# A change to a kernel

A Trainium2 kernel in Tile. Each change is traced through the code before it is run; then its result is given, and at the end why.

## The inputs

From the reference program:

~~~python
D_MODEL = 1024
BATCH = 1
SEQ = 1024
DEPTH = 1
EPS = 1e-6
N_BRANCH = 3
BRANCH_WIDTH = D_MODEL // 2
GLA_HEADS = 4
GLA_DV = BRANCH_WIDTH // GLA_HEADS
GLA_DK = GLA_DV // 2
GLA_RANK = 16
GLA_TAU = 16.0
GLA_CHUNK = 16
GLA_QK = GLA_HEADS * GLA_DK
GLA_V = GLA_HEADS * GLA_DV
SC_WIDTH = BRANCH_WIDTH
CONV_K = 3
DIL_PATTERNS = ((128, 1), (512, 4), (2048, 16))
DIL_GROUPS = len(DIL_PATTERNS)
DIL_HEADS = 4
DIL_HD = BRANCH_WIDTH // DIL_HEADS
DIL_W = DIL_GROUPS * DIL_HEADS * DIL_HD
DIL_BLOCK = 128
ROPE_THETA = 10000.0
D_FF = 2816
IN_SIZES = (GLA_QK, GLA_QK, GLA_V, GLA_V, GLA_RANK,
            SC_WIDTH, SC_WIDTH, SC_WIDTH,
            DIL_W, DIL_W, DIL_W)
IN_COLS = sum(IN_SIZES)
kernel_name = "hybrid_gated_gla_shortconv_dilated_attn"
_drawn_inputs = setup_inputs
def setup_inputs(seed: int = 0) -> dict:
    key = jax.random.key(seed)
    ks = jax.random.split(key, 24)
    f32 = jnp.float32
    def nrm(k, shape, scale):
        return jax.random.normal(k, shape, f32) * scale
    def gain(k, shape):
        return 1.0 + 0.02 * jax.random.normal(k, shape, f32)
    x = jax.random.normal(ks[0], (BATCH, SEQ, D_MODEL), f32)
    offset = jax.random.randint(ks[1], (BATCH, 1), 0, 4096, dtype=jnp.int32)
    positions = (offset + jnp.arange(SEQ, dtype=jnp.int32)[None, :]).astype(jnp.int32)
    return {
        "x": x,
        "positions": positions,
        "w_in": nrm(ks[2], (DEPTH, D_MODEL, IN_COLS), D_MODEL ** -0.5),
        "w_alpha_up": nrm(ks[3], (DEPTH, GLA_RANK, GLA_QK), GLA_RANK ** -0.5),
        "b_alpha": nrm(ks[4], (DEPTH, GLA_QK), 0.1),
        "gla_norm_g": gain(ks[5], (DEPTH, GLA_DV)),
        "sc_conv_w": nrm(ks[6], (DEPTH, CONV_K, SC_WIDTH), CONV_K ** -0.5),
        "w_gate": nrm(ks[7], (DEPTH, D_MODEL, N_BRANCH * D_MODEL), D_MODEL ** -0.5),
        "b_gate": nrm(ks[8], (DEPTH, N_BRANCH * D_MODEL), 0.02),
        "w_branch": nrm(ks[9], (DEPTH, N_BRANCH, BRANCH_WIDTH, D_MODEL), BRANCH_WIDTH ** -0.5),
        "w_mix_out": nrm(ks[10], (DEPTH, D_MODEL, D_MODEL), D_MODEL ** -0.5),
        "pre_mix_g": gain(ks[11], (DEPTH, D_MODEL)),
        "post_mix_g": gain(ks[12], (DEPTH, D_MODEL)),
        "pre_ffn_g": gain(ks[13], (DEPTH, D_MODEL)),
        "post_ffn_g": gain(ks[14], (DEPTH, D_MODEL)),
        "w_ff_gate": nrm(ks[15], (DEPTH, D_MODEL, D_FF), D_MODEL ** -0.5),
        "w_ff_up": nrm(ks[16], (DEPTH, D_MODEL, D_FF), D_MODEL ** -0.5),
        "ff_conv_w": nrm(ks[17], (DEPTH, CONV_K, D_FF), CONV_K ** -0.5),
        "ff_conv_b": nrm(ks[18], (DEPTH, D_FF), 0.02),
        "w_ff_down": nrm(ks[19], (DEPTH, D_FF, D_MODEL), D_FF ** -0.5),
    }
def setup_inputs(seed=0):
    import zlib
    import numpy as np
    out = dict(_drawn_inputs(seed))
    spreads = {}
    factors = {'b_alpha': 3.052,
     'gla_norm_g': 5.73,
     'b_gate': 8.0,
     'post_mix_g': 3.507,
     'pre_ffn_g': 3.299,
     'post_ffn_g': 4.964,
     'ff_conv_b': 4.892}
    for name, (base, spread) in spreads.items():
        noise = np.random.default_rng([zlib.crc32(name.encode()), seed]).standard_normal(out[name].shape)
        drawn = base * np.exp(spread * noise) if base else spread * noise
        out[name] = __import__('jax').numpy.asarray(drawn.astype(out[name].dtype))
    for name, factor in factors.items():
        out[name] = (out[name] * factor).astype(out[name].dtype)
    return out
~~~

## The kernel

This version passes the check below. Parts that the changes do not touch are left out, as marked.

~~~python
import math
from contextlib import ExitStack, nullcontext
import numpy as np
import concourse.bass as bass
from concourse import mybir
from concourse._compat import with_exitstack
F32 = mybir.dt.float32
F32R = mybir.dt.float32r
I32 = mybir.dt.int32
U8 = mybir.dt.uint8
AF = mybir.ActivationFunctionType
OP = mybir.AluOpType
T = 1024
D = 1024
FF = 2816
EPS = 1e-6
HD = 128
SCALE = HD ** -0.5
THETA = 10000.0
IN_COLS = 7696
COL_GQ, COL_GK, COL_GV, COL_GO, COL_A = 0, 256, 512, 1024, 1536
COL_SB, COL_SC, COL_SX = 1552, 2064, 2576
COL_DQ, COL_DK, COL_DV = 3088, 4624, 6160
NEG = -1.0e30
K_ID, K_MA, K_M2, K_INV = 0, 128, 384, 512
K_ALL = 513
M_ID, M_LV = 0, 128
M_ALL = 128 + 7 * 64
C_BG, C_SW, C_FW, C_FB, C_BA = 0, 24, 36, 102, 124
C_ALL = 126
# ... lines 31 to 48 left out
def two_pi_parts():
    parts, rest = [], 2.0 * math.pi
    for _ in range(5):
        e = math.floor(math.log2(rest))
        q = 2.0 ** (e - 5)
        v = math.floor(rest / q) * q
        parts.append(v)
        rest -= v
    parts.append(rest)
    return parts
@with_exitstack
def trunk(ctx: ExitStack, tc, x, positions, w_in, w_alpha_up, b_alpha, gla_norm_g, sc_conv_w,
# ... lines 61 to 63 left out
    V, S, G, PE = nc.vector, nc.scalar, nc.gpsimd, nc.tensor
    main = ctx.enter_context(tc.tile_pool(name="main", bufs=1))
    rawp = ctx.enter_context(tc.tile_pool(name="raw", bufs=3))
    wp = ctx.enter_context(tc.tile_pool(name="wp", bufs=2))
    sm = ctx.enter_context(tc.tile_pool(name="sm", bufs=2))
    psum = ctx.enter_context(tc.tile_pool(name="psum", bufs=1, space=bass.MemoryType.PSUM))
    dram = ctx.enter_context(tc.tile_pool(name="dram", bufs=1, space=bass.MemoryType.DRAM))
    def pt(tag, name):
        return psum.tile([128, 512], F32, name=name, tag=tag,
                         bufs={"g": 4, "s": 2, "t": 1, "o": 1}[tag])
    def slot(tag, shape, dt=F32, name=None):
        return main.tile(shape, dt, name=name or tag, tag=tag)
    d_sig = dram.tile([3 * D, T], F32, name="d_sig")
    d_ysc = dram.tile([512, T], F32, name="d_ysc")
    d_qk = dram.tile([2, 1536, T], F32, name="d_qk")
    d_gqk = dram.tile([512, T], F32, name="d_gqk")
    d_go = dram.tile([8, 128, 512], F32, name="d_go")
    d_v = dram.tile([3, T, 512], F32, name="d_v")
    d_x1 = dram.tile([T, D], F32, name="d_x1")
    d_act = dram.tile([FF, T], F32, name="d_act")
    d_st = [dram.tile([48, 128], F32, name=f"d_st{i}") for i in range(4)]
    d_c = [dram.tile([3, T], F32, name=f"d_c{i}") for i in range(4)]
    cst = main.tile([128, K_ALL], F32, name="cst")
    nc.sync.dma_start(cst[:, :128], const[:, :128])
    ident = cst[:, K_ID:K_ID + 128]
    maskA = cst[:, K_MA:K_MA + 256]
    mask2 = cst[:, K_M2:K_M2 + 128]
    mk = main.tile([128, M_ALL], U8, name="mk")
    identm = mk[:, :128]
    def row_bcast(dst, src, n, off=0):
        nc.sync.dma_start(dst, bass.AP(tensor=src.tensor, offset=src.offset + off, ap=[[0, 128], [1, n]]))
    x2 = x.rearrange("b t d -> (b t) d")
    out2 = out.rearrange("b t d -> (b t) d")
    w_in2 = w_in.rearrange("l r c -> (l r) c")
    w_gate2 = w_gate.rearrange("l r c -> (l r) c")
    w_br2 = w_branch.rearrange("l b r c -> (l b r) c")
    w_mix2 = w_mix_out.rearrange("l r c -> (l r) c")
    w_fg2 = w_ff_gate.rearrange("l r c -> (l r) c")
    w_fu2 = w_ff_up.rearrange("l r c -> (l r) c")
    w_fd2 = w_ff_down.rearrange("l r c -> (l r) c")
    eps = main.tile([128, 1], F32, name="eps")
    V.memset(eps, EPS)
    S.activation(sm.tile([128, 1], F32, name="rq"), eps, AF.Sqrt)
    def rstd(ss, n, w=1):
        if w == 2:
            s1 = sm.tile([128, 1], F32, name="rs")
            V.tensor_tensor(s1, ss[:, :1], ss[:, 1:], op=OP.add)
            ss, w = s1, 1
        q = sm.tile([128, w], F32, name="rq")
        S.activation(q, ss, AF.Sqrt, bias=eps, scale=1.0 / n)
        v = sm.tile([128, w], F32, name="rv")
        V.tensor_scalar(v, ss, 1.0 / n, EPS, op0=OP.mult, op1=OP.add)
        r0 = sm.tile([128, w], F32, name="rr")
        V.reciprocal(r0, q)
        t = sm.tile([128, w], F32, name="rt")
# ... lines 119 to 124 left out
        r = sm.tile([128, w], F32, name="ro")
        V.tensor_tensor(r, r0, t, op=OP.mult)
        return r
    def split(h, l, src, eng=V):
        S.activation(h, src, AF.Copy)
        eng.tensor_tensor(l, src, h.bitcast(F32), op=OP.subtract)
    class W:
        pass
    def wload(aps, shape):
        raws = []
        for ap in aps:
            raws.append(rawp.tile([128, shape[0] // len(aps), shape[1]], F32, name="raw", tag="raw"))
            nc.sync.dma_start(raws[-1], ap)
        return raws
    def wunit(aps, shape, pool=None, raws=None, eng=V):
        u = W()
        a, n = shape
        if pool is None:
            u.h = wp.tile([128, a, n], F32R, name="wh", tag="wh")
            u.l = wp.tile([128, a, n], F32R, name="wl", tag="wl")
        else:
            u.h, u.l = pool
        step = a // len(aps)
        for i, ap in enumerate(aps):
            raw = raws[i] if raws else wload([ap], [step, n])[0]
            split(u.h[:, i * step:(i + 1) * step], u.l[:, i * step:(i + 1) * step], raw, eng)
        return u
    def cols_of(src, c0, n=256, k=8):
        v = src.rearrange("(k p) c -> p k c", p=128)
        h = k // 2
        return [v[:, :h, c0:c0 + n], v[:, h:k, c0:c0 + n]], [k, n]
    def wcols(src, c0, n=256, k=8):
        return wunit(*cols_of(src, c0, n, k))
    def gemm_row(ps, u, c0, kw, kx, xs, st, en):
        a, b = u.h[:, kw, c0:c0 + 128], u.l[:, kw, c0:c0 + 128]
        for h in range(2):
            PE.matmul(ps[h], a, xs[h][0][:, kx, :], start=st, stop=False)
        for h in range(2):
            PE.matmul(ps[h], a, xs[h][1][:, kx, :], start=False, stop=False)
        for h in range(2):
            PE.matmul(ps[h], b, xs[h][0][:, kx, :], start=False, stop=en)
    def gemm(wl_, c0, ks, xs, name):
        ps = [pt("g", f"{name}{h}") for h in range(2)]
        wh, wl = wl_
        nk = len(ks)
        for i, (kw, kx) in enumerate(ks):
            st, en = i == 0, i == nk - 1
            a = wh[:, kw, c0:c0 + 128]
            b = wl[:, kw, c0:c0 + 128]
            for h in range(2):
                PE.matmul(ps[h], a, xs[h][0][:, kx, :], start=st, stop=False)
# ... lines 176 to 180 left out
    def gemm_by_part(us, xs, name, n, out, tags=(["g"] * 4,) * 2):
        nc_ = 2 * len(us)
        for h in range(2):
            ps = [pt(tags[h][c], f"{name}{h}") for c in range(nc_)]
            for t in range(0, 512, n):
                ts = slice(t, t + n)
                for c in range(nc_):
                    u, cs = us[c // 2], slice(c % 2 * 128, c % 2 * 128 + 128)
                    for k in range(8):
                        PE.matmul(ps[c][:, ts], u.h[:, k, cs], xs[h][0][:, k, ts], start=k == 0, stop=False)
                        PE.matmul(ps[c][:, ts], u.h[:, k, cs], xs[h][1][:, k, ts], start=False, stop=False)
                        PE.matmul(ps[c][:, ts], u.l[:, k, cs], xs[h][0][:, k, ts], start=False, stop=k == 7)
                    if t + n == 512:
                        out(c, h, ps[c])
    K8 = [(k, k) for k in range(8)]
    def block_sums(B, scratch, Ts):
        f = lambda h, c, j, cs: B[h][c][:, 4 * j:4 * j + 4, cs].bitcast(F32)
        for q in range(2):
            cs = slice(q * 256, q * 256 + 256)
            f12, t1, f22, t4 = [scratch[:, i].rearrange("p (k t) -> p k t", k=4) for i in range(4)]
            out = lambda i: (Ts[i][:, 0, :, cs], Ts[i][:, 1, :, cs])
            G.tensor_tensor(f12, f(1, 0, 0, cs), f(1, 1, 0, cs), op=OP.add)
            G.tensor_tensor(f22, f(1, 0, 1, cs), f(1, 1, 1, cs), op=OP.add)
            V.tensor_tensor(t1, f12, f(0, 0, 0, cs), op=OP.subtract)
            V.tensor_tensor(t1, t1, f(0, 1, 0, cs), op=OP.subtract)
            split(*out(0), t1)
            G.tensor_tensor(f12, f22, f12, op=OP.subtract)
            V.tensor_tensor(f22, f22, t1, op=OP.subtract)
            split(*out(1), f22)
            V.tensor_tensor(t4, f(0, 0, 1, cs), f22, op=OP.subtract)
            G.tensor_tensor(t4, t4, f(0, 1, 1, cs), op=OP.add)
            split(*out(2), f12)
            split(*out(3), t4)
    def seven(src, c0, B, Ts, tmp, dst, use):
        v = src.rearrange("(k p) c -> p k c", p=128)
        r0, r1 = wload([v[:, :4, c0:c0 + 256], v[:, 4:, c0:c0 + 256]], [8, 256])
        A11, A21, A12, A22 = r0[:, :, :128], r0[:, :, 128:], r1[:, :, :128], r1[:, :, 128:]
        s1, s2 = [t.rearrange("p (k c) -> p k c", k=4) for t in tmp]
        sets = []
        for i in range(2):
            sets.append([wp.tile([128, 4, 4, 128], F32R, name=n, tag=n) for n in ("wh", "wl")])
        op = lambda i: (sets[i // 4][0][:, i % 4], sets[i // 4][1][:, i % 4])
        split(*op(0), A11)
        split(*op(1), A12)
        G.tensor_tensor(s1, A21, A22, op=OP.add)
        split(*op(2), s1)
        G.tensor_tensor(s2, s1, A11, op=OP.subtract)
        split(*op(3), s2)
        G.tensor_tensor(s1, A12, s2, op=OP.subtract)
        split(*op(4), s1)
        G.tensor_tensor(A21, A11, A21, op=OP.subtract)
        split(*op(5), A21)
        split(*op(6), A22)
        blk = lambda j, l: (B[l][0][:, 4 * j:4 * j + 4], B[l][1][:, 4 * j:4 * j + 4])
        tt = lambda i: (Ts[i][:, 0], Ts[i][:, 1])
        def prod(ps, a, b, first):
            for k in range(4):
                for n, (x, y) in enumerate(((0, 0), (0, 1), (1, 0))):
                    PE.matmul(ps, a[x][:, k], b[y][:, k], start=first and k == 0 and n == 0,
                              stop=k == 3 and n == 2, skip_group_check=not first)
        X, Y, Z = pt("g", "sX"), pt("s", "sY"), pt("g", "sZ")
        prod(X, op(0), blk(0, 0), True)
        last_product()
        c11 = dst(0, 0)
        S.activation(c11, X, AF.Copy)
        prod(Y, op(1), blk(1, 0), True)
        V.tensor_tensor(c11, c11, Y, op=OP.add)
        prod(Z, op(2), tt(0), True)
        c22 = dst(1, 1)
        S.activation(c22, Z, AF.Copy)
        prod(X, op(3), tt(1), False)
        c12 = dst(0, 1)
        S.activation(c12, X, AF.Copy)
        use(0, 0, c11)
        prod(Z, op(4), blk(1, 1), False)
        V.tensor_tensor(c12, c12, Z, op=OP.add)
        prod(X, op(5), tt(2), False)
        V.tensor_tensor(c22, c22, X, op=OP.add)
        use(0, 1, c12)
        use(1, 1, c22)
        def rest():
            prod(X, op(6), tt(3), False)
            use(1, 0, X)
        pending.append(rest)
    pending = []
    def last_product():
        while pending:
            pending.pop(0)()
    class Ring:
        def __init__(self, aps):
            self.aps, self.n = aps, 0
        def __call__(self, *_):
            self.n += 1
            return self.aps[(self.n - 1) % len(self.aps)]
    def halves_ring(tags=("t0", "t1", "t2")):
        ts = [slot(t, [128, 2, 512], name="ring") for t in tags]
        return Ring([t[:, i] for t in ts for i in range(2)])
    H = [[main.tile([128, 8, 512], F32R, name=f"H{h}{c}", tag=f"H{h}{c}") for c in "hl"] for h in range(2)]
    def to_channels(src, t, dst):
        hh, hl = dst[t // 4]
        c0 = (t % 4) * 128
        for q in range(2):
            p = pt("s", "tr")
            for k in range(4):
                PE.transpose(p[:, k * 128:(k + 1) * 128], src[:, (q * 4 + k) * 128:(q * 4 + k + 1) * 128], ident)
            pv = p.rearrange("p (k t) -> p k t", k=4)
            split(hh[:, q * 4:q * 4 + 4, c0:c0 + 128], hl[:, q * 4:q * 4 + 4, c0:c0 + 128], pv)
    xg = [slot("G0", [128, 4, D], name="xg0"), slot("G1", [128, 4, D], name="xg1")]
    xn = slot("G2", [128, 4, D], name="xn")
    junk = slot("t1", [128, D], name="junk")
    gpre = slot("t0", [128, T], name="gpre")
    grow = slot("t2", [1, D], name="grow")
    ones = sm.tile([1, 128], F32, name="ones", bufs=1)
    V.memset(ones, 1.0)
# ... lines 295 to 310 left out
    for t in range(8):
        xt = xg[t // 4][:, t % 4]
        parts = [slice(0, 512), slice(512, 1024)] if t == 0 else [slice(None)]
        ss = sm.tile([128, len(parts)], F32, name="ss")
# ... lines 315 to 333 left out
    cols = main.tile([128, C_ALL], F32, name="cols")
# ... lines 335 to 337 left out
    ggl = main.tile([128, 128], F32, name="ggl")
    row_bcast(ggl, gla_norm_g, 128)
    wup = main.tile([32, 256], F32, name="wup")
# ... lines 341 to 343 left out
    ring = halves_ring()
    TS = [slot(f"G{i}", [128, 2, 4, 512], F32R, name=f"T{i}") for i in range(4)]
    STMP = [fr[:, 3, :512], fr[:, 3, 512:]]
    def gate_out(dt):
        def use(i, l, c, to=None):
            d = dt + i
            o = to if to is not None else (ring() if (i, l) == (1, 0) else c)
            S.activation(o, c, AF.Sigmoid, bias=cols[:, C_BG + d:C_BG + d + 1])
            nc.sync.dma_start(d_sig[d * 128:(d + 1) * 128, l * 512:l * 512 + 512], o)
        return use
# ... lines 354 to 359 left out
        def use_c(i, l, c):
            if (i, l) == (1, 0):
                S.activation(cx[1][:, hs(0)], c, AF.Copy)
        def use_x(i, l, c, jp=jp):
            V.tensor_tensor(cx[i][:, hs(l)], cx[i][:, hs(l)], c, op=OP.mult)
            if (i, l) in ((0, 1), (1, 0)):
                j = 2 * jp + i
                w = [cols[:, C_SW + 4 * a + j:C_SW + 4 * a + j + 1] for a in range(3)]
                S.activation(y[i], cx[i], AF.Copy, scale=w[2])
                V.scalar_tensor_tensor(y[i][:, 1:], cx[i][:, :T - 1], w[1], y[i][:, 1:], op0=OP.mult, op1=OP.add)
                V.scalar_tensor_tensor(y[i][:, 2:], cx[i][:, :T - 2], w[0], y[i][:, 2:], op0=OP.mult, op1=OP.add)
        def use_b(i, l, c, jp=jp):
            V.tensor_tensor(y[i][:, hs(l)], y[i][:, hs(l)], c, op=OP.mult)
            r = (2 * jp + i) * 128
            nc.sync.dma_start(d_ysc[r:r + 128, hs(l)], y[i][:, hs(l)])
# ... lines 375 to 379 left out
    pos = rawp.tile([128, T], I32, name="pos", tag="raw")
# ... lines 381 to 383 left out
    MAGIC = 1.5 * 2.0 ** 23
# ... lines 385 to 388 left out
    PI = 3.14159265
    V.tensor_scalar(nn, ang, PI, -2.0 * math.pi, op0=OP.is_gt, op1=OP.mult)
    V.tensor_tensor(ang, ang, nn, op=OP.add)
    V.tensor_scalar(nn, ang, -PI, 2.0 * math.pi, op0=OP.is_lt, op1=OP.mult)
    V.tensor_tensor(ang, ang, nn, op=OP.add)
# ... lines 394 to 402 left out
    DIL = (1, 4, 16)
    SW = Ring([fr[:, 2, :512], fr[:, 2, 512:]])
# ... lines 405 to 423 left out
    def gla_out(w):
        def use(i, l, c):
            o = ring() if (i, l) == (1, 0) else c
            if w == 0 or o is not c:
                S.activation(o, c, AF.Copy, scale=0.125 if w == 0 else 1.0)
            r = (2 * w + i) * 128
            nc.sync.dma_start(d_gqk[r:r + 128, l * 512:l * 512 + 512], o)
        return use
    seven(w_in2, COL_GQ, H, TS, STMP, ring, gla_out(0))
    seven(w_in2, COL_GK, H, TS, STMP, ring, gla_out(1))
    vops = Ring([wp.tile([128, 2, 4, 256], F32R, name=n, tag=n) for n in ("wh", "wl", "wh", "wl")])
    vsrc = [fr[:, i].rearrange("p (k c) -> p k c", k=4) for i in range(4)]
    vsrc = Ring(vsrc + [rawp.tile([128, 4, 256], F32, name="vsrc", tag="raw") for i in range(3)])
    vout = Ring([slot(t, [128, T], name="vout") for t in ("t0", "t1", "t2")])
    def seven_tok(g):
        v = w_in2.rearrange("(k p) c -> p k c", p=128)
        c0 = COL_DV + 512 * g
        A = {}
# ... lines 442 to 445 left out
        s1 = vsrc()
        def op(src):
            o = vops()
            split(o[:, 0], o[:, 1], src)
            return o
        def add(o, a, b, how=OP.subtract):
            G.tensor_tensor(o, a, b, op=how)
            return o
        blk = lambda j, l: (H[l][0][:, 4 * j:4 * j + 4], H[l][1][:, 4 * j:4 * j + 4])
        tt = lambda i: (TS[i][:, 0], TS[i][:, 1])
        def prod(ps, a, b, first):
            for t in range(4):
                o = ps[t // 2][:, t % 2 * 256:t % 2 * 256 + 256]
                ts = slice(t * 128, t * 128 + 128)
                for k in range(4):
                    for n, (x, y) in enumerate(((0, 0), (1, 0), (0, 1))):
                        PE.matmul(o, b[y][:, k, ts], a[:, x, k], start=first and t % 2 == 0 and k == 0 and n == 0,
                                  stop=k == 3 and n == 2, skip_group_check=not first or t % 2 == 1)
        def copy(c, ps):
            for h in range(2):
                S.activation(c[:, h * 512:h * 512 + 512], ps[h], AF.Copy)
        def plus(c, ps):
            for h in range(2):
                V.tensor_tensor(c[:, h * 512:h * 512 + 512], c[:, h * 512:h * 512 + 512], ps[h], op=OP.add)
        def store(c, i, l):
            nc.sync.dma_start(d_v[g, l * 512:l * 512 + 512, i * 256:i * 256 + 256].rearrange("(t p) e -> p t e", p=128),
                              c.rearrange("p (t e) -> p t e", t=4))
        X = [pt("g", "vX") for h in range(2)]
# ... lines 474 to 477 left out
        Y = [pt("s", "vY") for h in range(2)]
# ... lines 479 to 481 left out
        Z = [pt("g", "vZ") for h in range(2)]
# ... lines 483 to 495 left out
        def rest():
            prod(X, o, tt(3), False)
            c21 = vout()
            copy(c21, X)
            store(c21, 1, 0)
# ... lines 501 to 505 left out
    PQ = slot("G1", [128, 4, T], name="gPQ")
    for j in range(4):
        nc.sync.dma_start(qk[:, j], d_gqk[j * 128:(j + 1) * 128])
    wa_raw = rawp.tile([128, 8, 16], F32, name="wa_raw", tag="raw")
    wa = rawp.tile([128, 8, 32], F32R, name="wa", tag="raw")
# ... lines 511 to 542 left out
    def tok_piece(u, name, tp):
        p = pt("g", name).rearrange("p (a c) -> p a c", a=2)
        for a in range(2):
            t = 2 * tp + a
            hh, hl = H[t // 4]
            cs = slice((t % 4) * 128, (t % 4) * 128 + 128)
            for k in range(8):
                PE.matmul(p[:, a], hh[:, k, cs], u.h[:, k], start=k == 0, stop=False)
                PE.matmul(p[:, a], hh[:, k, cs], u.l[:, k], start=False, stop=False)
                PE.matmul(p[:, a], hl[:, k, cs], u.h[:, k], start=False, stop=k == 7)
        return p
# ... lines 554 to 579 left out
    sel = sm.tile([128, 2], F32, name="sel", bufs=1)
# ... lines 581 to 583 left out
    def gla_diag():
        p = pt("s", "gd")
        for a in range(2):
            V.tensor_tensor(dg, qk[:, a], qk[:, 2 + a], op=OP.mult)
            for b in range(8):
                c = 4 * b + 2 * a
                PE.matmul(p[:, c:c + 2], dg[:, b * 128:b * 128 + 128], sel, start=True, stop=True)
        for bp in range(4):
            V.copy_predicated(Sb[:, 2 * bp:2 * bp + 2].rearrange("p b h i -> p (b h) i"),
                              identm[:, None, :].to_broadcast([128, 8, 128]),
                              p[:, 8 * bp:8 * bp + 8, None].to_broadcast([128, 8, 128]))
# ... lines 595 to 597 left out
        halves = lambda f: f.rearrange("p (n w s) -> p n w s", w=2, s=s)
# ... lines 599 to 628 left out
    for _ in range(6):
# ... lines 630 to 634 left out
        for _ in range(2):
            next(more, None)
    for _ in more:
        pass
    def again(src, j, hi, lo, eng=V):
        raw = rawp.tile([128, T], F32, name="yr", tag="raw")
        nc.sync.dma_start(raw, src[j * 128:(j + 1) * 128])
        split(hi, lo, raw, eng)
    yh, yl, zh, zl = [main.tile([128, 4, T], F32R, name=f"y{t}", tag=t) for t in ("H0h", "H0l", "H1h", "H1l")]
# ... lines 644 to 646 left out
    wps = Ring([wp.tile([128, 2, 4, 256], F32R, name=n, tag=n) for n in ("wh", "wl")])
    m01 = [wp.tile([128, 2, T], F32, name="m01", tag=n) for n in ("wh", "wl")]
    m01 = [t[:, i] for t in m01 for i in range(2)] + [b4[:, i] for i in range(4)]
    dec = sm.tile([128, 2, 8], F32, name="dec", bufs=1)
# ... lines 651 to 662 left out
        ins = S.activation(kin[:, 2 * bp:2 * bp + 2], p.rearrange("p (b c) -> p b c", c=256), AF.Copy)
    ssg = sm.tile([128, 32], F32, name="ssg", bufs=1)
# ... lines 665 to 713 left out
    QK = Ring([b0[:, i] for i in range(4)] + [b1[:, i] for i in range(2)])
    VB = Ring([b2[:, i] for i in range(4)])
    OT = [b3[:, i] for i in range(4)] + [b1[:, i] for i in (2, 3)]
    SP = [slot(t, [128, 2, 512], name="sp") for t in ("t0", "t2")]
    SP = Ring([t[:, i] for t in SP for i in range(2)])
    PTs = slot("t1", [128, 2, 512], name="pts")
    def own(ap, g, h=None):
        return ap if g == 0 else ap.rearrange("p (m r) -> p r m", r=DIL[g])
    ORDER = [(j, g) for j in range(4) for g in (0, 1, 2)]
    qs, ks, vs = [[None] * 12 for _ in range(3)]
    def load_qk(n, w):
        j, g = ORDER[n]
        dst = QK()
        r = (g * 4 + j) * 128
        if g == 2 and w == 0:
            for h in range(2):
                nc.sync.dma_start(dst.rearrange("p (r h m) -> p h r m", h=2, r=16)[:, h],
                                  d_qk[w, r:r + 128, h * 512:h * 512 + 512].rearrange("p (r m) -> p r m", r=16))
        else:
            nc.sync.dma_start(dst, d_qk[w, r:r + 128])
        (qs, ks)[w][n] = dst
# ... lines 735 to 748 left out
    def keys(x, g, b0, b1):
        if g == 0:
            return x[:, b0 * 128:b1 * 128]
        if g == 1:
            return x.rearrange("p (h r m) -> p r h m", h=2, r=4)[:, b0 // 2, b0 % 2:b0 % 2 + b1 - b0]
        return x.rearrange("p (h r m) -> p r h m", h=2, r=16)[:, 2 * b0:2 * b0 + 2]
    stats = [None] * 4
    steps = {}
    def place(s):
        return (s // 4, s % 4, *ORDER[s // 4])
    def scores(s):
        n, bp, j, g = place(s)
        if s % 12 == 0:
            stats[j] = sm.tile([128, 48], F32, name="st", bufs=3)
# ... lines 763 to 771 left out
        for bb in range(2):
# ... lines 773 to 778 left out
            nm = sm.tile([128, 1], F32, name="nm", bufs=4)
# ... lines 780 to 783 left out
    def turn(s):
        sb, prev = steps[s]
        pT = pt("to"[s % 2], "pT")
        parts = [(bb, w) for bb in range(2) for w in range(2) if w == 1 or prev[bb]]
        for i, (bb, w) in enumerate(parts):
            PE.transpose(pT[:, i * 128:i * 128 + 128], sb[:, bb, w * 128:w * 128 + 128], ident)
        S.activation(PTs[:, s % 2, :len(parts) * 128], pT[:, :len(parts) * 128], AF.Copy)
        steps[s] = parts, prev
# ... lines 792 to 810 left out
    def combine(j):
# ... lines 812 to 818 left out
        R = RR[:, :768].rearrange("p (g s i) -> p g s i", g=3, s=2)
# ... lines 820 to 831 left out
        V.tensor_tensor(as_(M, 2), as_(M, 2), tok(2, 0), op=OP.max)
# ... lines 833 to 840 left out
        V.tensor_tensor(as_(Dn, 2), as_(Dn, 2), tok(2, 1), op=OP.add)
# ... lines 842 to 850 left out
        E = V if j == 3 else G
# ... lines 852 to 869 left out
    def branch_w(b, dp):
        return w_br2[b * 512:b * 512 + 512].rearrange("(k p) c -> p k c", p=128)[:, :, dp * 256:dp * 256 + 256]
    def branch_unit(b, dp):
        u = W()
        o = wps()
        u.h, u.l = o[:, 0], o[:, 1]
        if b == 2 and dp == 1:
            raw = raw_2_1
        else:
            raw = rawp.tile([128, 4, 256], F32, name="raw", tag="raw")
            nc.sync.dma_start(raw, branch_w(b, dp))
        split(u.h, u.l, raw, V if b == 1 and dp < 2 or b == 2 else G)
        return u
    EARLY = 20
    PACE = [1] * 16 + [0, 1] * 16
    FINAL = "c p 0 p x c 1 p y p c c c p p 2 c p p c p p z c c c c c"
    ALL = ("pe", "v", "s", "g", "d")
    units, sigs = {}, {}
    def ahead(i, gate=True):
        b, d = (1, 0, 2)[i // 8], i % 8
        if d % 2 == 0 and i // 2 not in units:
            units[i // 2] = branch_unit(b, d // 2)
        if gate and i not in sigs:
            sigs[i] = SG() if b == 2 else rawp.tile([128, T], F32, name="sg", tag="raw")
            nc.sync.dma_start(sigs[i], d_sig[b * D + d * 128:b * D + (d + 1) * 128])
    def proj(i0, X, first):
        for d in range(8):
            i = i0 + d
# ... lines 898 to 901 left out
            for k in range(4):
                gemm_row(ps, u, d % 2 * 128, k, k, X, k == 0, k == 3)
                if k == 1 and i < 15:
                    ahead(i + 1)
                if k < 3:
                    yield
            o = m01[d] if first else sg
            for h in range(2):
                hs = slice(h * 512, h * 512 + 512)
                V.tensor_tensor(o[:, hs], sg[:, hs], ps[h], op=OP.mult)
            if not first:
                G.tensor_tensor(m01[d], m01[d], sg, op=OP.add)
            yield
    places = {}
    def filler():
        yield from proj(0, halves_of(zh, zl), True)
        t = [main.tile([128, 4, T], F32, name=f"c{t}", tag=t) for t in ("H1h", "H1l")]
        places["cb"] = [t[0][:, i] for i in range(2)]
        places["rr"] = t[0][:, 2]
        places["vt"] = t[0][:, 3]
        places["yd"] = [t[1][:, i] for i in range(4)]
        yield from proj(8, halves_of(yh, yl), False)
    rest = filler()
    for i in range(EARLY):
        with tc.issue_after(ins.ins) if i else nullcontext():
            next(rest)
    for n in range(2):
# ... lines 929 to 931 left out
    ENGINES = dict(pe=mybir.EngineType.PE, v=V.engine, s=S.engine, g=G.engine, d=nc.sync.engine)
    last = {}
    def queued(f, *a, on=("pe",)):
        n0 = len(nc.cur_bb.bb.instructions)
        with ExitStack() as es:
            for e in on:
                if e in last:
                    es.enter_context(tc.issue_after(last[e]))
            f(*a)
        for i in nc.cur_bb.bb.instructions[n0:]:
            for e in on:
                if i.engine == ENGINES[e]:
                    last[e] = i
# ... lines 945 to 951 left out
    for s in range(48):
# ... lines 953 to 959 left out
        n = s // 4 + 2
        if s % 4 == 0 and n < 12:
            load_qk(n, 0)
            load_qk(n, 1)
            load_v(n)
        if s % 12 == 11:
            sums.append(combine(s // 12))
        if sums and places and s < 47:
            queued(next, sums[0], None)
            if sums[0].gi_frame is None:
                sums.pop(0)
    SG = Ring([b1[:, 0], b1[:, 1], slot("t1", [128, T], name="m2"), slot("t2", [128, T], name="m2")])
    raw_2_1 = slot("t0", [128, 4, 256], name="raw")
    queued(nc.sync.dma_start, raw_2_1, branch_w(2, 1), on=ALL)
    dh = slot("G0", [128, 4, T], F32R, name="dh")
    dl = slot("G2", [128, 4, T], F32R, name="dl")
    X2 = halves_of(dh, dl)
    for c in sums[:-1]:
        for _ in c:
            pass
    done = sums[-1]
    for what in FINAL.split():
        if what == "c":
            queued(next, done, None, on=ALL)
# ... lines 984 to 987 left out
        else:
            i = int(what)
            queued(split, dh[:, i], dl[:, i], places["yd"][i], on=ALL)
    assert next(rest, None) is None and rest.gi_frame is None
    Mg = [[main.tile([128, 8, 512], F32R, name=f"M{h}{c}", tag=f"H{h}{c}") for c in "hl"] for h in range(2)]
    def merge(d, ps, what=(0, 1)):
        m = sigs[16 + d]
        for h in range(2):
            for i in what:
                hs = slice(h * 512, h * 512 + 512)
                if i == 0:
                    V.tensor_tensor(m[:, hs], m[:, hs], ps[h], op=OP.mult)
                else:
                    (G if d < 4 else V).tensor_tensor(m[:, hs], m[:, hs], m01[d][:, hs], op=OP.add)
                    split(Mg[h][0][:, d], Mg[h][1][:, d], m[:, hs])
    v = w_mix2.rearrange("(k p) c -> p k c", p=128)
    mixw = [[None, None], [None, None]]
    late, early = [[wp.tile([128, 4, 512], F32R, name=n, tag=n) for n in ("wh", "wl")] for _ in range(2)]
    def mix_unit(n, i, pool, eng):
        mixw[n][i] = wunit([v[:, 4 * i + 2 * j:4 * i + 2 * j + 2, n * 512:n * 512 + 512] for j in range(2)], [4, 512],
                           pool=pool, eng=eng)
    queued(ahead, 19, on=ALL)
    first = [[pt(t, "p2") for t in tags] for tags in ("gg", "gg", "ss", "to")]
    for ks_ in (range(3), range(3, 4)):
        for d in range(4):
            for k in ks_:
                gemm_row(first[d], units[8 + d // 2], d % 2 * 128, k, k, X2, k == 0, k == 3)
            if ks_[0] == 3:
                merge(d, first[d], (0,))
                if d == 1:
                    queued(ahead, 20, False, on="d")
    mw = slot("G3", [128, 2, 4, 512], F32R, name="mw")
    with tc.issue_after(last["d"]):
        mix_unit(0, 1, (mw[:, 0], mw[:, 1]), G)
        for d in range(4):
# ... lines 1023 to 1025 left out
    for d in range(4, 8):
        ps = gemm((units[8 + d // 2].h, units[8 + d // 2].l), d % 2 * 128, [(k, k) for k in range(4)], X2, "p2")
        queued(merge, d, ps, on=("s", "v"))
        if d == 5:
            mw = slot("G1", [128, 2, 4, 512], F32R, name="mw")
            mix_unit(1, 1, (mw[:, 0], mw[:, 1]), G)
    queued(mix_unit, 1, 0, late, V, on=("s", "v"))
    gb = slot("G2", [128, 4, T], name="gb")
    row_bcast(gb[:, 0], post_mix_g, D)
    row_bcast(gb[:, 1], pre_ffn_g, D)
    F = [None, None]
    def mix_tile(t):
        hh, hl = Mg[t // 4]
        cs = slice((t % 4) * 128, (t % 4) * 128 + 128)
        ps = [pt("g", "mx") for n in range(2)]
        for n, k in [(n, k) for n in range(2) for k in range(8)]:
            wh, wl = mixw[n][k // 4].h[:, k % 4], mixw[n][k // 4].l[:, k % 4]
            PE.matmul(ps[n], hh[:, k, cs], wh, start=k == 0, stop=False)
            PE.matmul(ps[n], hh[:, k, cs], wl, start=False, stop=False)
            PE.matmul(ps[n], hl[:, k, cs], wh, start=False, stop=k == 7)
        return ps
    def norms(t, ps):
        xt = slot("t0", [128, D], name="xt")
        nc.sync.dma_start(xt, x2[t * 128:(t + 1) * 128])
        x1 = gb[:, 2 + t % 2]
        ss2 = sm.tile([128, 2], F32, name="ss2")
        h2 = slot(("t1", "t2")[t % 2], [128, D], name="h2")
        for n in range(2):
            S.activation(h2[:, n * 512:n * 512 + 512], ps[n], AF.Square, accum_out=ss2[:, n:n + 1])
# ... lines 1055 to 1058 left out
        V.tensor_tensor(x1, x1, xt, op=OP.add)
        nc.sync.dma_start(d_x1[t * 128:(t + 1) * 128], x1)
        ss = sm.tile([128, 1], F32, name="ss")
# ... lines 1062 to 1065 left out
    def into_channels(t, h2):
        if t == 0:
            F[0] = [slot("G0", [128, 8, 512], F32R, name="F0h"), slot("G4", [128, 8, 512], F32R, name="F0l")]
        if t == 4:
            F[1] = [main.tile([128, 8, 512], F32R, name=f"F1{c}", tag=f"H0{c}") for c in "hl"]
        to_channels(h2, t, F)
# ... lines 1072 to 1074 left out
        if t < 7:
            ps = mix_tile(t + 1)
        into_channels(t, h2)
    NCH = 11
    fb = slot("G2", [128, 4, T], name="fb")
    FT = [slot(t, [128, 2, 4, 512], F32R, name="FT") if t[0] == "G" else
          main.tile([128, 2, 4, 512], F32R, name="FT", tag=t) for t in ("H1h", "H1l", "G1", "G3")]
    def conv(ft, y, ps, hs=(0, 1)):
        w = [cols[:, C_FW + 22 * a + ft:C_FW + 22 * a + ft + 1] for a in range(3)]
        for h in hs:
            yy = y[:, h * 512:h * 512 + 512]
            S.activation(yy, ps[h], AF.Copy, scale=w[2])
            V.scalar_tensor_tensor(yy[:, 1:], ps[h][:, :511], w[1], yy[:, 1:], op0=OP.mult, op1=OP.add)
            V.scalar_tensor_tensor(yy[:, 2:], ps[h][:, :510], w[0], yy[:, 2:], op0=OP.mult, op1=OP.add)
            if h:
                V.scalar_tensor_tensor(yy[:, :1], ps[0][:, 511:], w[1], yy[:, :1], op0=OP.mult, op1=OP.add)
                V.scalar_tensor_tensor(yy[:, :2], ps[0][:, 510:], w[0], yy[:, :2], op0=OP.mult, op1=OP.add)
            S.activation(yy, yy, AF.Gelu_apprx_tanh, bias=cols[:, C_FB + ft:C_FB + ft + 1])
    first = [wcols(w_fg2, 0), wcols(w_fu2, 0)]
    pg = [[None, None], [None, None]]
    ys = [slot(t, [128, T], name="fy") for t in ("t0", "t1")]
    def gate_or_value(c, h, ps):
        f = c % 2
        if c < 2:
            pg[f][h] = ps
            conv(f, ys[f], pg[f], (h,))
        else:
            hs = slice(h * 512, h * 512 + 512)
            V.tensor_tensor(ys[f][:, hs], ys[f][:, hs], ps, op=OP.mult)
            if h:
                nc.sync.dma_start(d_act[f * 128:(f + 1) * 128], ys[f])
    gemm_by_part(first, F, "fg", 512, gate_or_value, [["g", "g", "t", "o"]] * 2)
    block_sums(F, fb, FT)
    ring = halves_ring()
    yring = Ring([fb[:, i] for i in (0, 1, 3)])
    STMP = [fb[:, 2, :512], fb[:, 2, 512:]]
    for c in range(1, NCH):
        got = {}
        y = [yring(), yring()]
        def use_g(i, l, ap, c=c, y=y, got=got):
            got[i, l] = ap
            if (i, l) in ((0, 1), (1, 0)):
                conv(2 * c + i, y[i], (got[i, 0], got[i, 1]))
        def use_u(i, l, ap, c=c, y=y):
            hs = slice(l * 512, l * 512 + 512)
            V.tensor_tensor(y[i][:, hs], y[i][:, hs], ap, op=OP.mult)
            if (i, l) in ((0, 1), (1, 0)):
                r = (2 * c + i) * 128
                nc.sync.dma_start(d_act[r:r + 128], y[i])
        seven(w_fg2, c * 256, F, FT, STMP, ring, use_g)
        seven(w_fu2, c * 256, F, FT, STMP, ring, use_u)
    last_product()
    acc = [main.tile([128, 2, 4, 512], F32, name="acc", tag=t) for t in ("H1h", "H1l")]
    C11, C12, C21, C22 = [t[:, i] for t in acc for i in range(2)]
    srcs = []
    for t in ("G0", "G4", "H0h"):
        u = slot(t, [128, 2, 2, 2, 512], name="src")
        srcs.append([u[:, i] for i in range(2)])
    tmps = [slot(t, [128, 2, 512], name="tmp") for t in ("t0", "t1", "t2")]
    pairs = Ring([(*u, t[:, 0], t[:, 1]) for u, t in zip(srcs, tmps)])
    places = [wp.tile([128, 4, 512], F32R, name=n, tag=n) for n in ("wh", "wl")]
    fb = slot("H0l", [128, 2, 4, 512], F32R, name="ops")
    places += [fb[:, i] for i in range(2)]
    places += [wp.tile([128, 4, 512], F32R, name=n, tag=n) for n in ("wh", "wl")]
    for t in ("G2", "G1", "G3"):
        fb = slot(t, [128, 2, 4, 512], F32R, name="ops")
        places += [fb[:, i] for i in range(2)]
    places = Ring(places)
    gpost = rawp.tile([128, D], F32, name="gpost", tag="raw")
    row_bcast(gpost, post_ffn_g, D)
    last_x1, order, taken = [], [], {}
    LEAD = 3
    behind = []
    def finish(t, ys):
        xt = rawp.tile([128, D], F32, name="x1r", tag="raw") if t < 4 else last_x1[t - 4]
        nc.sync.dma_start(xt, d_x1[t * 128:(t + 1) * 128])
        ss2 = sm.tile([128, 2], F32, name="ss2")
        for n in (1, 0):
            S.activation(pt("t", "sq"), ys[n], AF.Square, accum_out=ss2[:, n:n + 1])
            if t < 7 or n:
                G.tensor_tensor(ys[n], ys[n], gpost[:, n * 512:n * 512 + 512], op=OP.mult)
        with tc.high_priority() if t > 5 else nullcontext():
            r = rstd(ss2, D, 2)
        if t == 7:
            V.tensor_tensor(ys[0], ys[0], gpost[:, :512], op=OP.mult)
        for n in range(2):
            ns = slice(n * 512, n * 512 + 512)
            if t == 6 and n:
                S.activation(ys[n], ys[n], AF.Copy, scale=r)
                G.tensor_tensor(ys[n], ys[n], xt[:, ns], op=OP.add)
            else:
                V.scalar_tensor_tensor(ys[n], ys[n], r, xt[:, ns], op0=OP.mult, op1=OP.add)
            nc.sync.dma_start(out2[t * 128:(t + 1) * 128, ns], ys[n])
    def down(cs, first, last):
        n = len(cs)
        src = [pairs() for c in cs]
        v2 = [[d_act[(2 * c + f) * 128:(2 * c + f + 1) * 128] for f in range(2)] for c in cs]
        w2 = [[w_fd2[(2 * c + f) * 128:(2 * c + f + 1) * 128] for f in range(2)] for c in cs]
        for f in range(2):
            for j in range(n):
                for x, v in zip(src[j][:2], (v2, w2)):
                    nc.sync.dma_start(x[:, f].rearrange("p a t -> p (a t)"), v[j][f])
        def operands(i, j):
            a, b, s, t = src[j]
            a11, a21, a12, a22 = a[:, 0, 0], a[:, 0, 1], a[:, 1, 0], a[:, 1, 1]
            b11, b12, b21, b22 = b[:, 0, 0], b[:, 0, 1], b[:, 1, 0], b[:, 1, 1]
            def sub(o, x, y, eng=G, op=OP.subtract):
                if eng is not G:
                    eng.tensor_tensor(o, x, y, op=op)
                    return
                with tc.issue_after(behind[0].ins) if behind else nullcontext():
                    behind[:] = [eng.tensor_tensor(o, x, y, op=op)]
            eb = V if first else G
            if i == 1:
                return a11, b11
            if i == 2:
                return a12, b21
            if i == 5:
                sub(s, a21, a22, op=OP.add)
                sub(b11, b12, b11, eb)
                return s, b11
            if i == 6:
                sub(s, s, a11)
                sub(t, b22, b11)
                return s, t
            if i == 3:
                sub(a12, a12, s)
                return a12, b22
            if i == 7:
                sub(a21, a11, a21)
                sub(b12, b22, b12)
                return a21, b12
            sub(b21, b21, t)
            return a22, b21
        def product(i):
            ops = []
            order.append(i)
            for j in range(n):
                o = places()
                for x, p in enumerate(operands(i, j)):
                    with tc.issue_after(taken[order[-1 - LEAD]].ins) if len(order) > LEAD and order[-1 - LEAD] in taken else nullcontext():
                        split(o[:, 2 * x], o[:, 2 * x + 1], p)
                ops.append(o)
            return ops
        def tile(ps, ops, t, start):
            ts = slice(t * 128, t * 128 + 128)
            for j, o in enumerate(ops):
                for x, (a, b) in enumerate(((0, 2), (0, 3), (1, 2))):
                    PE.matmul(ps, o[:, a, ts], o[:, b], start=start and j == 0 and x == 0,
                              stop=j == n - 1 and x == 2, skip_group_check=not start)
        def into(c, t, ps, fresh=False):
            if first and fresh:
                return S.activation(c[:, t], ps, AF.Copy)
            return V.tensor_tensor(c[:, t], c[:, t], ps, op=OP.add)
        if last:
            last_x1[:] = [src[j][i][:, f].rearrange("p a t -> p (a t)") for j in range(2) for f in (1, 0) for i in range(2)][:4]
        X = [pt("g", "fX") for t in range(4)]
        side = lambda: [pt(tag, "fZ") for tag in ("s", "s", "t", "o")]
        o = product(1)
        for t in range(4):
            tile(X[t], o, t, True)
            taken[1] = into(C11, t, X[t], True)
        o = product(2)
        Y = side()
        for t in range(4):
            tile(Y[t], o, t, True)
            taken[2] = into(C11, t, Y[t])
        o = product(5)
        Z = side()
        for t in range(4):
            tile(Z[t], o, t, True)
            taken[5] = into(C22, t, Z[t], True)
        o = product(6)
        for t in range(4):
            tile(X[t], o, t, False)
            taken[6] = into(C12, t, X[t], True)
        o = product(3)
        for t in range(4):
            tile(Z[t], o, t, False)
            taken[3] = into(C12, t, Z[t])
            if last:
                finish(t, (C11[:, t], C12[:, t]))
        o7, o4 = product(7), product(4)
        def p7(t):
            tile(X[t], o7, t, False)
            with tc.high_priority() if last else nullcontext():
                taken[7] = into(C22, t, X[t])
        p7(0)
        for t in range(4):
            if t < 3:
                p7(t + 1)
            tile(X[t], o4, t, False)
            with tc.high_priority() if last else nullcontext():
                taken[4] = into(C21, t, X[t], True)
            if last:
                finish(4 + t, (C21[:, t], C22[:, t]))
# ... lines 1271 to 1274 left out
_INS = ['x', 'positions', 'w_in', 'w_alpha_up', 'b_alpha', 'gla_norm_g', 'sc_conv_w', 'w_gate', 'b_gate',
        'w_branch', 'w_mix_out', 'pre_mix_g', 'post_mix_g', 'pre_ffn_g', 'post_ffn_g',
        'w_ff_gate', 'w_ff_up', 'ff_conv_w', 'ff_conv_b', 'w_ff_down']
_OUTS = [((1, 1024, 1024), 'float32')]
def kernel(**inputs):
# ... lines 1280 to 1284 left out
    given = [(n, np.ascontiguousarray(inputs[n])) for n in _INS]
    given += list(zip(("const", "masks"), constants()))
    for name, a in given:
        arrays[f"in_{name}_dram"] = a
        args.append(nc.dram_tensor(f"in_{name}_dram", a.shape, mybir.dt.from_np(a.dtype), kind="ExternalInput").ap())
    for i, (shape, dtype) in enumerate(_OUTS):
        dt = mybir.dt.from_np(np.dtype(dtype))
        args.append(nc.dram_tensor(f"out_{i}_dram", shape, dt, kind="ExternalOutput").ap())
    with _tile.TileContext(nc) as tc:
        trunk(tc, *args)
    r = _run(nc, [arrays], core_ids=[0])
    return r.results[0]["out_0_dram"]
~~~

## The check

Each version is built for the chip and then run in the instruction-level simulator with its race detector on. The run must end, and the outputs must be finite and agree with the reference within bounds. A version can fail by a data race, a semaphore race, a deadlock, NaN or inf, wrong values, a read of memory that it has not written, or a refusal by the build. The simulator fills memory that was never written with NaN and refuses most reads of bytes that still belong to an earlier tile. Tile gives a tile its slot at its first write; tiles of one tag take their slots in the order in which the code first writes them, while other ready work may be reordered; a deadlock over slots is found when the kernel is built.

## Change 1, to the kernel above

~~~diff
--- before.py
+++ after.py
@@ -80,7 +80,7 @@
     d_go = dram.tile([8, 128, 512], F32, name="d_go")
     d_v = dram.tile([3, T, 512], F32, name="d_v")
     d_x1 = dram.tile([T, D], F32, name="d_x1")
-    d_act = dram.tile([FF, T], F32, name="d_act")
+    d_fa = dram.tile([FF // 256, 128, 7, 2, 512], F32, name="d_fa")
     d_st = [dram.tile([48, 128], F32, name=f"d_st{i}") for i in range(4)]
     d_c = [dram.tile([3, T], F32, name=f"d_c{i}") for i in range(4)]
     cst = main.tile([128, K_ALL], F32, name="cst")
@@ -1090,6 +1090,28 @@
                 V.scalar_tensor_tensor(yy[:, :1], ps[0][:, 511:], w[1], yy[:, :1], op0=OP.mult, op1=OP.add)
                 V.scalar_tensor_tensor(yy[:, :2], ps[0][:, 510:], w[0], yy[:, :2], op0=OP.mult, op1=OP.add)
             S.activation(yy, yy, AF.Gelu_apprx_tanh, bias=cols[:, C_FB + ft:C_FB + ft + 1])
+    stage = Ring([F[1][i][:, 2 * j:2 * j + 2] for i in range(2) for j in range(2)])
+    PRODUCTS = (1, 2, 5, 6, 3, 7, 4)
+    def keep(c, i, ap):
+        o = stage()
+        split(o[:, 0], o[:, 1], ap)
+        nc.sync.dma_start(d_fa[c, :, PRODUCTS.index(i)], o.bitcast(F32))
+    def forms(c, y, il):
+        (a11, a21), (a12, a22) = [(t[:, :512], t[:, 512:]) for t in y]
+        if il == (0, 0):
+            keep(c, 1, a11)
+        if il == (1, 1):
+            keep(c, 4, a22)
+            G.tensor_tensor(a22, a21, a22, op=OP.add)
+            keep(c, 5, a22)
+            G.tensor_tensor(a21, a11, a21, op=OP.subtract)
+            keep(c, 7, a21)
+            G.tensor_tensor(a22, a22, a11, op=OP.subtract)
+            keep(c, 6, a22)
+        if il == (1, 0):
+            keep(c, 2, a12)
+            G.tensor_tensor(a12, a12, a22, op=OP.subtract)
+            keep(c, 3, a12)
     first = [wcols(w_fg2, 0), wcols(w_fu2, 0)]
     pg = [[None, None], [None, None]]
     ys = [slot(t, [128, T], name="fy") for t in ("t0", "t1")]
@@ -1101,11 +1123,11 @@
         else:
             hs = slice(h * 512, h * 512 + 512)
             V.tensor_tensor(ys[f][:, hs], ys[f][:, hs], ps, op=OP.mult)
-            if h:
-                nc.sync.dma_start(d_act[f * 128:(f + 1) * 128], ys[f])
     gemm_by_part(first, F, "fg", 512, gate_or_value, [["g", "g", "t", "o"]] * 2)
     block_sums(F, fb, FT)
-    ring = halves_ring()
+    for il in ((0, 0), (1, 1), (1, 0)):
+        forms(0, ys, il)
+    ring = halves_ring(("t2", "t0", "t1"))
     yring = Ring([fb[:, i] for i in (0, 1, 3)])
     STMP = [fb[:, 2, :512], fb[:, 2, 512:]]
     for c in range(1, NCH):
@@ -1118,27 +1140,20 @@
         def use_u(i, l, ap, c=c, y=y):
             hs = slice(l * 512, l * 512 + 512)
             V.tensor_tensor(y[i][:, hs], y[i][:, hs], ap, op=OP.mult)
-            if (i, l) in ((0, 1), (1, 0)):
-                r = (2 * c + i) * 128
-                nc.sync.dma_start(d_act[r:r + 128], y[i])
+            forms(c, y, (i, l))
         seven(w_fg2, c * 256, F, FT, STMP, ring, use_g)
         seven(w_fu2, c * 256, F, FT, STMP, ring, use_u)
     last_product()
     acc = [main.tile([128, 2, 4, 512], F32, name="acc", tag=t) for t in ("H1h", "H1l")]
     C11, C12, C21, C22 = [t[:, i] for t in acc for i in range(2)]
-    srcs = []
-    for t in ("G0", "G4", "H0h"):
-        u = slot(t, [128, 2, 2, 2, 512], name="src")
-        srcs.append([u[:, i] for i in range(2)])
-    tmps = [slot(t, [128, 2, 512], name="tmp") for t in ("t0", "t1", "t2")]
-    pairs = Ring([(*u, t[:, 0], t[:, 1]) for u, t in zip(srcs, tmps)])
-    places = [wp.tile([128, 4, 512], F32R, name=n, tag=n) for n in ("wh", "wl")]
-    fb = slot("H0l", [128, 2, 4, 512], F32R, name="ops")
-    places += [fb[:, i] for i in range(2)]
-    places += [wp.tile([128, 4, 512], F32R, name=n, tag=n) for n in ("wh", "wl")]
-    for t in ("G2", "G1", "G3"):
-        fb = slot(t, [128, 2, 4, 512], F32R, name="ops")
-        places += [fb[:, i] for i in range(2)]
+    two = lambda t, shape, dt, name: [slot(t, [128, 2, *shape], dt, name=name)[:, i] for i in range(2)]
+    ws = [ap for t in ("G0", "H0h", "H0l") for ap in two(t, (2, 2, 512), F32, "src")]
+    tmps = [ap for t in ("t0", "t1", "t2") for ap in two(t, (512,), F32, "tmp")]
+    pairs = Ring(list(zip(ws, tmps)))
+    wpp = lambda: [wp.tile([128, 4, 512], F32R, name=n, tag=n) for n in ("wh", "wl")]
+    places = wpp() + two("G4", (4, 512), F32R, "ops") + wpp()
+    for t in ("G1", "G3", "G2"):
+        places += two(t, (4, 512), F32R, "ops")
     places = Ring(places)
     gpost = rawp.tile([128, D], F32, name="gpost", tag="raw")
     row_bcast(gpost, post_ffn_g, D)
@@ -1168,52 +1183,37 @@
     def down(cs, first, last):
         n = len(cs)
         src = [pairs() for c in cs]
-        v2 = [[d_act[(2 * c + f) * 128:(2 * c + f + 1) * 128] for f in range(2)] for c in cs]
-        w2 = [[w_fd2[(2 * c + f) * 128:(2 * c + f + 1) * 128] for f in range(2)] for c in cs]
         for f in range(2):
-            for j in range(n):
-                for x, v in zip(src[j][:2], (v2, w2)):
-                    nc.sync.dma_start(x[:, f].rearrange("p a t -> p (a t)"), v[j][f])
-        def operands(i, j):
-            a, b, s, t = src[j]
-            a11, a21, a12, a22 = a[:, 0, 0], a[:, 0, 1], a[:, 1, 0], a[:, 1, 1]
+            for c, (b, _) in zip(cs, src):
+                r = (2 * c + f) * 128
+                nc.sync.dma_start(b[:, f].rearrange("p a t -> p (a t)"), w_fd2[r:r + 128])
+        def right(i, j):
+            b, t = src[j]
             b11, b12, b21, b22 = b[:, 0, 0], b[:, 0, 1], b[:, 1, 0], b[:, 1, 1]
-            def sub(o, x, y, eng=G, op=OP.subtract):
+            def sub(o, x, y, eng=G):
                 if eng is not G:
-                    eng.tensor_tensor(o, x, y, op=op)
+                    eng.tensor_tensor(o, x, y, op=OP.subtract)
                     return
                 with tc.issue_after(behind[0].ins) if behind else nullcontext():
-                    behind[:] = [eng.tensor_tensor(o, x, y, op=op)]
-            eb = V if first else G
-            if i == 1:
-                return a11, b11
-            if i == 2:
-                return a12, b21
+                    behind[:] = [eng.tensor_tensor(o, x, y, op=OP.subtract)]
             if i == 5:
-                sub(s, a21, a22, op=OP.add)
-                sub(b11, b12, b11, eb)
-                return s, b11
+                sub(b11, b12, b11, V if first else G)
             if i == 6:
-                sub(s, s, a11)
                 sub(t, b22, b11)
-                return s, t
-            if i == 3:
-                sub(a12, a12, s)
-                return a12, b22
             if i == 7:
-                sub(a21, a11, a21)
                 sub(b12, b22, b12)
-                return a21, b12
-            sub(b21, b21, t)
-            return a22, b21
+            if i == 4:
+                sub(b21, b21, t)
+            return {1: b11, 2: b21, 5: b11, 6: t, 3: b22, 7: b12, 4: b21}[i]
         def product(i):
             ops = []
             order.append(i)
             for j in range(n):
                 o = places()
-                for x, p in enumerate(operands(i, j)):
-                    with tc.issue_after(taken[order[-1 - LEAD]].ins) if len(order) > LEAD and order[-1 - LEAD] in taken else nullcontext():
-                        split(o[:, 2 * x], o[:, 2 * x + 1], p)
+                nc.sync.dma_start(o[:, :2].bitcast(F32), d_fa[cs[j], :, PRODUCTS.index(i)])
+                p = right(i, j)
+                with tc.issue_after(taken[order[-1 - LEAD]].ins) if len(order) > LEAD and order[-1 - LEAD] in taken else nullcontext():
+                    split(o[:, 2], o[:, 3], p)
                 ops.append(o)
             return ops
         def tile(ps, ops, t, start):
@@ -1227,7 +1227,7 @@
                 return S.activation(c[:, t], ps, AF.Copy)
             return V.tensor_tensor(c[:, t], c[:, t], ps, op=OP.add)
         if last:
-            last_x1[:] = [src[j][i][:, f].rearrange("p a t -> p (a t)") for j in range(2) for f in (1, 0) for i in range(2)][:4]
+            last_x1[:] = [b[:, f].rearrange("p a t -> p (a t)") for b, _ in (pairs(), pairs()) for f in range(2)]
         X = [pt("g", "fX") for t in range(4)]
         side = lambda: [pt(tag, "fZ") for tag in ("s", "s", "t", "o")]
         o = product(1)
~~~

### Trace

**1. The hunks in order.**
- `d_act` goes. `d_fa`, [11, 128, 7, 2, 512] F32 in DRAM, arrives.
- `stage`, `PRODUCTS`, `keep` and `forms` are new. They touch `F[1]` columns 0:4 (tags H0h, H0l), the `y` tiles and `d_fa`.
- For chunk 0 the store goes, `forms(0, ys, il)` runs after `block_sums`, and the ring is taken as t2, t0, t1.
- `use_u` calls `forms` in place of the `d_act` store.
- Buffers for `down`: `two` makes `ws` (G0, H0h, H0l), `tmps` (t0, t1, t2) and the `places` in G4, G1, G3, G2. `pairs` grows from three entries to six, `places` stays at twelve.
- `down` loads only weights. `right` gives the b operand, and `product` reads the a operand by DMA from `d_fa`.
- `last_x1` takes two further `pairs()`.

**2. Does `stage` overwrite live data in `F[1]`?** Its entries are `F[1][i][:, 0:2]` and `[:, 2:4]`. In `seven`, `blk(j, l)` reads `B[l][..][:, 4 * j:4 * j + 4]`, and the calls are `blk(0, 0)`, `blk(1, 0)` and `blk(1, 1)`. From `B[1]` only columns 4:8 are read. The last readers of columns 0:4 are `gemm_by_part` and `block_sums`, both written before the first `forms`. The staging area is dead data by then.

**3. Are the seven left operands right?** The old code had a11 = f0 left, a21 = f0 right, a12 = f1 left, a22 = f1 right, and the unpacking of `y` matches. At (0,0) form 1 is a11. At (1,1) form 4 is a22, form 5 is a21+a22, form 7 is a11−a21, and form 6 is form 5 minus a11. At (1,0) form 2 is a12 and form 3 is a12 minus form 6. The old `operands` gives the same expressions. `seven` calls `use` in the order (0,0), (0,1), (1,1), (1,0), so a21 is multiplied before (1,1) reads it, and a22 holds form 6 when (1,0) reads it.

**4. Does the late (1,0) call find its `y` intact?** `yring` has fb0, fb1, fb3. Chunk 1 takes (fb0, fb1), chunk 2 (fb3, fb0), chunk 3 (fb1, fb3). The pending call of chunk 1 touches only y[1] = fb1 and runs in the first `last_product()` of chunk 2. Chunk 3 writes fb1 later. For chunk 10 the call after the loop drains it. The `G.tensor_tensor` calls have SBUF operands only, so GpSimd's lack of a PSUM path does not matter.

**5. Is `d_fa` written before it is read?** Every chunk 0..10 makes seven `keep` calls with indices 0..6 of `PRODUCTS`. `product(i)` reads `d_fa[cs[j], :, PRODUCTS.index(i)]`, [128, 2, 512], into `o[:, :2].bitcast(F32)`, the same shape and same dtype. No cast is asked of the sync queue, which the Trainium skill reserves to GpSimd. The two halves are the high and low parts that `split` made, and `tile` uses indices 0 and 1 as before, with b in 2 and 3.

**6. Is the chunk 0 ring change safe?** `ys` lie in t0 and t1. All their accesses, `forms(0, ...)` included, stand before the ring's first write to t0. Taking t2 first only gives them time. It closes by program order.

**7. How many tiles does `two` make?** The line is `two = lambda t, shape, dt, name: [slot(t, [128, 2, *shape], dt, name=name)[:, i] for i in range(2)]`. The call to `slot` stands inside the comprehension's element expression, so it is evaluated for i = 0 and again for i = 1. `slot` is `main.tile(shape, dt, name=name or tag, tag=tag)`, a fresh tile each time. The removed code called `u = slot(...)` once and then took `u[:, i] for i in range(2)`: one tile, two halves.

So `two("G0", (2, 2, 512), F32, "src")` gives tile A with half 0 used and tile B with half 1 used, both [128, 2, 2, 2, 512] and both under tag G0. Pool `main` has `bufs=1`. A and B compete for one slot; they are not two halves of one buffer. The same holds for H0h, H0l, t0, t1, t2, G4, G1, G3 and G2.

**8. Can A be released before B is first written?** A's slot is freed only after all of A's accesses. `ws` is [A(G0), B(G0), A(H0h), B(H0h), A(H0l), B(H0l)], and `pairs` hands them out cyclically. The calls of `down` are left out, so group sizes are not assumed. There are `NCH = 11` chunks to multiply, one `pairs()` per chunk, taken here in call order:
- use 0: A(G0), loaded with weights and read by `right`;
- use 1: B(G0), first written by its weight DMA;
- use 6: A(G0) again, loaded and read by `right`.

B's first write at use 1 waits for A's last access, at use 6 or later. Can use 6 run without use 1? Its load overwrites A after the earlier readers. Its reads are splits into `places`, which feed the matmuls of a `down`. If both uses fall in different groups, the PSUM tiles `X = [pt("g", "fX") for t in range(4)]` fill all four g slots. A later group's X waits until the earlier group's X is released, after that group's `tile(X[t], ...)` matmuls, which need the operands of use 1. If they fell in one group, the matmuls would be chained in one accumulation. B's operands wait for A, and A's later work waits for B's.

**9. Is there a nearer cycle, independent of the eleven chunks?** `places` is two wp tiles, A(G4), B(G4), two wp tiles, then A/B for G1, G3, G2: twelve entries. Place 2 is A(G4), place 3 is B(G4), and place 14 is A(G4) again. Place 3 is first written by the `d_fa` DMA. It needs the G4 slot, held by A until A's last use, place 14 or later. The seven products of one chunk already make seven places, so place 14 arrives by the third chunk. The split or DMA into place 14 is followed by matmuls on PE in later products, whose PSUM tiles wait on the matmuls of place 3. Those matmuls wait for its operands, hence for the G4 slot. This is a second circular wait of the same kind.

**10. Could reordering break the circle?** Other ready work may move, but first writes of one tag keep their order, and A's release needs all accessors of A. The late accesses of A cannot become complete while the earlier group's products are unfinished. No schedule satisfies both.

**11. The rest, briefly.** `last_x1` gives four [128, 1024] views from two later pairs, which do not overlap the current group's weights when it holds at most four chunks. `right` keeps the old b updates in the order 5, 6, 7, 4. The DRAM growth is about 29 MB against gigabytes of HBM. A builder rule about F32R data that arrived by DMA is not known here; the Trainium skill does not say.

**12. Weighing.** The arithmetic, the staging area and the DRAM traffic hold. The fault is the `slot` call inside the comprehension of `two`: two tiles share a one-slot tag and are used alternately through rings. It does not depend on timing. The forecast is a slot deadlock, found when the kernel is built, before any value is computed.

Verdict before the run: it deadlocks (chance of passing: 4 in 100).

### Result

The version deadlocked.

~~~text
DeadlockException: Deadlock detected!
Tile src_13534 (needed by I-13560, InstDMACopy from kernel.py::1189) is waiting for a slot of tag 'G0' of pool 'main' (bufs=1); all of that tag's slots are held by src_13533.
Tile ops_13548 (needed by I-13604, InstDMACopy from kernel.py::1213) is waiting for a slot of tag 'G4' of pool 'main' (bufs=1); all of that tag's slots are held by ops_13547.
Tile ops_13552 (needed by I-13683, InstDMACopy from kernel.py::1213) is waiting for a slot of tag 'G1' of pool 'main' (bufs=1); all of that tag's slots are held by ops_13551.
Tile x1r_14878 (needed by I-14879, InstDMACopy from kernel.py::1165) is waiting for a slot of tag 'raw' of pool 'raw' (bufs=3); all of that tag's slots are held by gpost_13557, x1r_14806, x1r_14842.
Tile fZ_13647 (needed by I-13651, InstMatmult from kernel.py::1223) is waiting for a slot of tag 's' of pool 'psum' (bufs=2); all of that tag's slots are held by fZ_13607, fZ_13608.
Tile fZ_13649 (needed by I-13665, InstMatmult from kernel.py::1223) is waiting for a slot of tag 't' of pool 'psum' (bufs=1); all of that tag's slots are held by fZ_13609.
Tile fZ_13650 (needed by I-13672, InstMatmult from kernel.py::1223) is waiting for a slot of tag 'o' of pool 'psum' (bufs=1); all of that tag's slots are held by fZ_13610.
Tile ops_13554 (needed by I-13718, InstDMACopy from kernel.py::1213) is waiting for a slot of tag 'G3' of pool 'main' (bufs=1); all of that tag's slots are held by ops_13553.
Tile ops_13556 (needed by I-13753, InstDMACopy from kernel.py::1213) is waiting for a slot of tag 'G2' of pool 'main' (bufs=1); all of that tag's slots are held by ops_13555.
Tile src_13536 (needed by I-13822, InstDMACopy from kernel.py::1189) is waiting for a slot of tag 'H0h' of pool 'main' (bufs=1); all of that tag's slots are held by src_13535.
Tile src_13538 (needed by I-14194, InstDMACopy from kernel.py::1189) is waiting for a slot of tag 'H0l' of pool 'main' (bufs=1); all of that tag's slots are held by src_13537.
[cut]
~~~

## Trying a fix

Step 7 found it: `two` calls `slot` per element. src_13533 and src_13534 are those twins under G0, ops_13547 and ops_13548 under G4; H0h, H0l, G1, G3 and G2 repeat it. The message is cut. One tile per tag must supply both halves, which mends every caller.

~~~diff
--- before.py
+++ after.py
@@ -1147,5 +1147,7 @@
     acc = [main.tile([128, 2, 4, 512], F32, name="acc", tag=t) for t in ("H1h", "H1l")]
     C11, C12, C21, C22 = [t[:, i] for t in acc for i in range(2)]
-    two = lambda t, shape, dt, name: [slot(t, [128, 2, *shape], dt, name=name)[:, i] for i in range(2)]
+    def two(t, shape, dt, name):
+        u = slot(t, [128, 2, *shape], dt, name=name)
+        return [u[:, i] for i in range(2)]
     ws = [ap for t in ("G0", "H0h", "H0l") for ap in two(t, (2, 2, 512), F32, "src")]
     tmps = [ap for t in ("t0", "t1", "t2") for ap in two(t, (512,), F32, "tmp")]
~~~

Each tag then has one tile for the whole of `down`, so six `pairs` and twelve `places` need no second slot; the two `wpp()` calls fit the two wp buffers. Sizes stay at 16 KiB and 4 KiB per partition. The seven forms and the staging columns check out by the code. Risks left: a build rule on F32R bytes that arrive by DMA, and the omitted group sizes against the six-entry ring. Both look smaller than the evidence for success. Chance of passing: 84 in 100.

The patched version passed the check.

The pass confirms that one tile per tag supplies both halves for every caller of `two`, and that the F32R bytes arriving by DMA from the DRAM tile `d_fa` meet no refusal in this check; the patched version was not run on a chip. The patch cures the fault. It gives up no part of the change and adds no order: both halves were always meant to share one buffer. The printed lines show no other place to mend.

## Why change 1 failed

The rule that decides the case is the code's `bufs=1` for pool `main`: a second tile of a tag gets its slot only after the last access of the first. With one buffer, a ring therefore cannot deal a second tile of the tag and then come back to the first when the work on that return waits for work that needs the second. Before the change, `u = slot(...)` stood outside `[u[:, i] for i in range(2)]`, so each tag supplied one tile and two views of it.

On a chip. The build stops while the instructions are being ordered, so no program exists and nothing reaches a chip.

The trace in hindsight. The forecast was right. Step 7 decided it by evaluating `slot` once per trip of the comprehension, and steps 8 and 9 followed the tiles round both rings. The message confirms both waits, `G0` at I-13560 and `G4` at I-13604.

Among the steps that hold are 7 and 9, with their twelve places and the return to the first `G4` tile at place 14.

Step 8 had no calls of `down` to read and argued by cases. The message's numbering likely fits two chunks in the first group, since I-13604 comes just before the tiles `fZ_13607` to `fZ_13610`. The pass of the patched version settles step 11's doubt about F32R data that arrives by DMA only for the loads from the DRAM tile `d_fa`, in this check.

To carry over. When a refactor moves tile allocation into a helper or comprehension, count how often the allocating call is evaluated per tag and compare that with `bufs`. If a ring then deals more tiles of one tag than `bufs` allows, check whether the earlier tile's last use can come before the later tile's first write.
